# A change to a kernel

A Trainium2 kernel in raw Bass. Each change is traced through the code before it is run; then its result is given, and at the end why.

## The inputs

From the reference program:

~~~python
D_MODEL = 1024
BATCH = 1
SEQ = 256
DEPTH = 2
DEC_BATCH = 8
DEC_SEQ = 8
PAST_LEN = 2048
PAGE_SIZE = 128
N_META = 16
MIX_WIDTH = D_MODEL
POOL_WIDTH = MIX_WIDTH // 2
CONV_WIDTH = MIX_WIDTH - POOL_WIDTH
POOL_WINDOWS = (2, 4, 8, 16)
N_POOL_GROUPS = len(POOL_WINDOWS)
POOL_GROUP = POOL_WIDTH // N_POOL_GROUPS
POOL_BUF = max(POOL_WINDOWS) - 1
CONV_KERNEL = 31
CONV_BUF = CONV_KERNEL - 1
IN_COLS = POOL_WIDTH + 2 * CONV_WIDTH
D_FF = ((8 * D_MODEL // 3 + 255) // 256) * 256
N_EXPERTS = 8
TOP_K = 2
EXPERT_FF = 7 * D_MODEL // 2
N_DENSE = (DEPTH + 1) // 2
N_MOE = DEPTH // 2
RMS_EPS = 1e-6
LN_EPS = 1e-5
kernel_name = 'hybrid_pool_conformer_conv_decoder_step'
_drawn_inputs = setup_inputs
def setup_inputs(seed: int = 0) -> dict:
    key = jax.random.key(seed)
    ks = jax.random.split(key, 24)
    f32 = jnp.float32
    def nrm(k, shape, scale):
        return jax.random.normal(k, shape, f32) * scale
    return {
        'x_prompt': nrm(ks[0], (BATCH, SEQ, D_MODEL), 1.0),
        'x_sample': nrm(ks[1], (DEC_BATCH, DEC_SEQ, D_MODEL), 1.0),
        'state_pool': nrm(ks[2], (DEPTH, DEC_BATCH, POOL_BUF, POOL_WIDTH), 1.0),
        'state_conv': nrm(ks[3], (DEPTH, DEC_BATCH, CONV_BUF, CONV_WIDTH), 0.5),
        'meta_tokens': nrm(ks[4], (N_META, D_MODEL), 1.0),
        'norm1_g': 1.0 + nrm(ks[5], (DEPTH, D_MODEL), 0.02),
        'w_in': nrm(ks[6], (DEPTH, D_MODEL, IN_COLS), D_MODEL ** -0.5),
        'pool_w': nrm(ks[7], (DEPTH, N_POOL_GROUPS, POOL_GROUP, POOL_GROUP), POOL_GROUP ** -0.5),
        'pool_scale': 1.0 + nrm(ks[8], (DEPTH, POOL_WIDTH), 0.02),
        'conv_dw_w': nrm(ks[9], (DEPTH, CONV_KERNEL, CONV_WIDTH), CONV_KERNEL ** -0.5),
        'conv_dw_b': nrm(ks[10], (DEPTH, CONV_WIDTH), 0.02),
        'conv_ln_g': 1.0 + nrm(ks[11], (DEPTH, CONV_WIDTH), 0.02),
        'conv_ln_b': nrm(ks[12], (DEPTH, CONV_WIDTH), 0.02),
        'conv_pw_w': nrm(ks[13], (DEPTH, CONV_WIDTH, CONV_WIDTH), CONV_WIDTH ** -0.5),
        'w_out': nrm(ks[14], (DEPTH, MIX_WIDTH, D_MODEL), MIX_WIDTH ** -0.5),
        'norm2_g': 1.0 + nrm(ks[15], (DEPTH, D_MODEL), 0.02),
        'ffn_w_gate': nrm(ks[16], (N_DENSE, D_MODEL, D_FF), D_MODEL ** -0.5),
        'ffn_w_up': nrm(ks[17], (N_DENSE, D_MODEL, D_FF), D_MODEL ** -0.5),
        'ffn_w_down': nrm(ks[18], (N_DENSE, D_FF, D_MODEL), D_FF ** -0.5),
        'router_w': nrm(ks[19], (N_MOE, D_MODEL, N_EXPERTS), D_MODEL ** -0.5),
        'moe_w_gate': nrm(ks[20], (N_MOE, N_EXPERTS, D_MODEL, EXPERT_FF), D_MODEL ** -0.5),
        'moe_w_up': nrm(ks[21], (N_MOE, N_EXPERTS, D_MODEL, EXPERT_FF), D_MODEL ** -0.5),
        'moe_w_down': nrm(ks[22], (N_MOE, N_EXPERTS, EXPERT_FF, D_MODEL), EXPERT_FF ** -0.5),
        'final_norm_g': 1.0 + nrm(ks[23], (D_MODEL,), 0.02),
    }
def setup_inputs(seed=0):
    import zlib
    import numpy as np
    out = dict(_drawn_inputs(seed))
    spreads = {}
    factors = {}
    for name, (base, spread) in spreads.items():
        noise = np.random.default_rng([zlib.crc32(name.encode()), seed]).standard_normal(out[name].shape)
        drawn = base * np.exp(spread * noise) if base else spread * noise
        out[name] = jnp.asarray(drawn.astype(out[name].dtype))
    for name, factor in factors.items():
        out[name] = (out[name] * factor).astype(out[name].dtype)
    return out
~~~

## The kernel

This version passes the check below. Parts that the changes do not touch are left out, as marked.

~~~python
import math
from contextlib import ExitStack
import concourse.bass as bass
from concourse import mybir
F32 = mybir.dt.float32
F32R = mybir.dt.float32r
I32 = mybir.dt.int32
U32 = mybir.dt.uint32
ALU = mybir.AluOpType
ACT = mybir.ActivationFunctionType
AX = mybir.AxisListType
ds = bass.ds
P = 128
MM_BANKS = 6
RAW = 6
# ... lines 16 to 18 left out
def hybrid_trunk(nc, x_prompt, x_sample, state_pool, state_conv, meta_tokens, norm1_g, w_in, pool_w,
# ... lines 20 to 22 left out
    D = x_prompt.shape[2]
    SEQ, META = x_prompt.shape[1], meta_tokens.shape[0]
    DB, DS = x_sample.shape[0], x_sample.shape[1]
    L = w_in.shape[0]
    PW = state_pool.shape[3]
    CW = state_conv.shape[3]
    PB, CB = state_pool.shape[2], state_conv.shape[2]
    TAPS = conv_dw_w.shape[1]
# ... lines 31 to 33 left out
    KD = D // P
    TP = META + SEQ
    T = TP + DB * DS
    TT = T // 3
    KC = CW // P
    NG = PW // P
    NFT = FF // P
    WINDOWS = [2 << g for g in range(NG)]
    assert (L, KD, KC, NG, T % 3) == (2, 8, 4, 4, 0) and TT <= P
    PSEG, CSEG = PB + TP, CB + TP
# ... lines 44 to 49 stand in the diff
    Y_ORDER = (1, 0, 2, 3)
    DIAG_TAPS = SLOT // P
    VAR_AT = ((0, 1, 2), (1, 1, 5))
    WARM = (12, 10)
    PE_TAPS = (TAPS,) * len(PE_TILES)
    DIAG_PARTS = [[(0, DIAG_TAPS), (DIAG_TAPS, n)] for n in PE_TAPS]
    N_DIAG = 2 * len(PE_TILES)
    W_AT, D_AT = (0, 1, 2, 5, 6, 11), (3, 4, 7, 8, 9, 10)
    S_POOL_W, S_PW, S_OUT = 12, 13, 14
    ACT_DIAG = (0, 1, 5)
    MIX_SLOTS = 12 + N_DIAG
    DOWN_PARTS = [[6, 6, 5, 5], [6, 6, 5, 5], [8, 8, 6], [8, 8, 6]]
    FFN_BASE = MIX_SLOTS
    N_GU = 2 * (FF // 256)
    DOWN_BASE = FFN_BASE + N_GU
    MIX_BASE = [0, DOWN_BASE + sum(len(x) for x in DOWN_PARTS)]
    MOE_BASE = MIX_BASE[1] + MIX_SLOTS
# ... lines 67 to 80 left out
    GROUP = {}
# ... lines 82 to 109 left out
    with ExitStack() as ctx:
        def sem(name):
            return ctx.enter_context(nc.semaphore(name))
        def sb(name, shape, dt=F32, at=ctx):
            return at.enter_context(nc.sbuf_tensor(name, shape, dt))
# ... lines 115 to 119 left out
        ones = sb("ones", [P, P])
        before = sb("before", [P, P])
# ... lines 122 to 129 left out
        NG1, NG2, PSC, DWB, LNG, LNB = (0, KD), (16, KD), (32, NG), (40, KC), (48, KC), (56, KC)
        def col(l, which, k):
            c = which[0] + l * which[1] + k
            return params[:, c:c + 1]
        def tap(l, c, j):
            at = 64 + (l * KC + c) * TAPS + j
            return params[:, at:at + 1]
# ... lines 137 to 139 left out
        x_hi = sb("x_hi", [P, KD, T], F32R, dense)
        x_lo = sb("x_lo", [P, KD, T], F32R, dense)
# ... lines 142 to 147 left out
        y_pool = sb("y_pool", [P, NG, T], F32, mixer)
        m_hi = sb("m_hi", [P, KD, T], F32R, mixer)
        m_lo = sb("m_lo", [P, KD, T], F32R, mixer)
        pool_ext = sb("pool_ext", [P, NG, PEXT], F32, mixer)
        conv_ext = sb("conv_ext", [P, KC, CEXT], F32, mixer)
# ... lines 153 to 156 left out
        e_hi = m_hi[:, KC:, :].rearrange("p k t -> p (k t)")[:, 0:3 * CSEG].rearrange("p (c t) -> p c t", c=3)
        e_lo = m_lo[:, KC:, :].rearrange("p k t -> p (k t)")[:, 0:3 * CSEG].rearrange("p (c t) -> p c t", c=3)
# ... lines 159 to 163 left out
        first = ExitStack()
# ... lines 165 to 223 left out
        ps = ctx.enter_context(nc.psum_tensor("ps", [P, 8, 512], F32))
        SUM_BANK, TOKEN_SUMS = ps[:, 6, 0:T], ps[0:TT, 7, 0:3]
# ... lines 226 to 228 left out
        CONV_SUM = ps[:, 7, P:P + TP]
# ... lines 230 to 232 left out
        mm_done, evac = sem("mm_done"), sem("evac")
# ... lines 234 to 240 left out
        pooled, pooled_hi, pooled_lo = sem("pooled"), sem("pooled_hi"), sem("pooled_lo")
# ... lines 242 to 246 left out
        ln_centred, ln_sq = sem("ln_centred"), sem("ln_sq")
        ln_scaled, ln_act, ln_lo = sem("ln_scaled"), sem("ln_act"), sem("ln_lo")
# ... lines 249 to 290 left out
        def store_tiles(eng, half):
            cols = slice(D // 2 * half, D // 2 * (half + 1))
# ... lines 293 to 338 left out
        def pooled_at(g):
            k, hi, lo = (4 + g, x_hi, x_lo) if g in POOL_ORDER[2:] else (g - 2, m_hi, m_lo)
            return hi[:, k, :], lo[:, k, :]
# ... lines 342 to 391 left out
        def split_hi_dense(act, n):
            r, hi, lo = parts(n, slot_size(n))
            if is_diag(n):
# ... lines 395 to 402 left out
                for j in range(taps):
                    at = (l * KC + c) * TAPS + a + j
                    if k in ACT_DIAG:
                        nc.scalar.activation(hi[:, j * P:(j + 1) * P], ident[:], ACT.Copy,
                                             scale=tap_hi[:, at:at + 1].bitcast(F32)).then_inc(diag_hi_act, 1)
# ... lines 408 to 414 left out
        def split_lo_dense(dve, n):
            r, hi, lo = parts(n, slot_size(n))
# ... lines 417 to 437 left out
        def split_lo_pass(dve, p, i):
            r, hi, lo = parts(MOE_BASE + i)
# ... lines 440 to 443 left out
        def _(sp):
# ... lines 445 to 449 left out
            for n, (src, nk, ncol) in enumerate(SLOTS):
# ... lines 451 to 454 left out
                dst = raw[:, n % RAW, 0:nk * ncol].rearrange("p (k n) -> p k n", k=nk)
# ... lines 456 to 462 left out
                if FFN_BASE + RAW <= n <= FFN_BASE + RAW + CHUNKS:
                    c = n - FFN_BASE - RAW
                    for dst in ([xg_chunks[c]] if c < CHUNKS else []) + [obuf_chunks[c]]:
                        sp.dma_start(dst.rearrange("p (k n) -> p k n", k=KD),
                                     ones[:].unsqueeze(1).broadcast_to([P, KD, P])).then_inc(filled, 16)
            def load_expert(p, e):
                for j in range(NJ):
# ... lines 470 to 473 left out
                    for i, w, half, jj in todo:
# ... lines 475 to 477 left out
                        if w is moe_w_down:
                            src = we[:, (4 * jj + 2 * half) * P:(4 * jj + 2 * half + 2) * P, :]
                            src = src.rearrange("a (k p) n -> p (a k) n", p=P)
                            dst = raw_slot(n).rearrange("p (k n) -> p k n", k=2)
                        else:
                            src = we[:, 4 * half * P:4 * (half + 1) * P, 512 * jj:512 * (jj + 1)]
                            src = src.rearrange("a (k p) n -> p (a k) n", p=P)
                            dst = raw_slot(n).rearrange("p (k n) -> p k n", k=4)
                        sp.dma_start(dst, src).then_inc(landed[n % RAW], 16)
# ... lines 487 to 513 left out
        def _(pool):
            step = [0]
            def link(ins):
                step[0] += 1
                ins.then_inc(pool_step, 1)
                pool.wait_ge(pool_step, step[0])
# ... lines 520 to 544 left out
            def mixer_layer(l):
# ... lines 546 to 554 left out
                    squares(2 * l)
                else:
                    pool.wait_ge(evac, GROUP[("x", KD - 1)] + 1)
                    pool.wait_ge(taps_read, 1)
                link(nc.gpsimd.memset(pool_ext[:, :, 0:PB], 0.0))
                link(nc.gpsimd.memset(conv_ext[:, :, 0:CB], 0.0))
                pool.sem_inc(ext_zero, 1)
                for g in POOL_ORDER:
                    pool.wait_ge(evac, GROUP[("win", l, g)] + 1)
                    src, shift = pool_ext[:, g, :], 1
                    for s in range(g + 1):
                        dst = win_sum[:, s % 2, :]
                        lo = 2 * shift - 1
                        link(nc.gpsimd.tensor_tensor(dst[:, lo:PEXT], src[:, lo:PEXT],
                                                     src[:, lo - shift:PEXT - shift], ALU.add))
                        src, shift = dst, 2 * shift
                    mean, win = win_sum[:, (g + 1) % 2, :], WINDOWS[g]
                    link(nc.gpsimd.tensor_scalar(mean[:, PB:PEXT], src[:, PB:PEXT], 1.0 / win, 0.0,
                                                 ALU.mult, ALU.add))
                    link(nc.gpsimd.tensor_tensor(mean[:, PB:PB + win - 1], src[:, PB:PB + win - 1],
# ... lines 575 to 590 left out
                else:
                    pool.wait_ge(mm_done, GROUP[("pool", 1, POOL_ORDER[-1])] + 1)
# ... lines 593 to 595 left out
                for i, (dst, rows) in enumerate(state_dsts(l)):
                    pool.wait_ge(evac, GROUP[("state", l, i)] + 1)
                    pool.dma_start(dst, state_io[0:rows, i, :]).then_inc(state_stored, 16)
# ... lines 599 to 658 left out
            pool.dma_start(last_bc, last_row.rearrange("(a t) -> a t", a=1).broadcast_to([P, T])).then_inc(last_landed, 16)
# ... lines 660 to 677 left out
        def split_hi_gu(act, i, s):
            r, hi, _ = parts(FFN_BASE + s)
            act.wait_ge(landed[(FFN_BASE + s) % RAW], i * 16 + loads(FFN_BASE + s))
            act.wait_ge(mm_done, i * 12 + (GU0 + 2 * (s - SPLIT + 1)))
            nc.scalar.activation(hi, r, ACT.Copy).then_inc(hi_done, 1)
        def split_lo_gu(dve, i, s):
            r, hi, lo = parts(FFN_BASE + s)
            dve.wait_ge(hi_done, i * 6 + (FFN_BASE + s + 1))
            nc.vector.tensor_tensor(lo, r, hi.bitcast(F32), ALU.subtract).then_inc(lo_done, 1)
        @block.scalar
        def _(act):
            split_to, split_at = splitter(act, split_hi_dense)
            step = [0]
            for (at, n), w in ((NG1, norm1_g), (NG2, norm2_g), (PSC, pool_scale), (DWB, conv_dw_b),
                               (LNG, conv_ln_g), (LNB, conv_ln_b)):
# ... lines 693 to 695 left out
            def x_hi_parts(i, l, which, ks=range(KD)):
                for k in ks:
                    if k == 0:
                        act.wait_ge(evac, max(h_group(i, 0), GROUP[("params",)] + 1))
                    act.wait_ge(evac, h_group(i, k))
# ... lines 701 to 707 stand in the diff
                        flat = dump[0:TT].rearrange("p k t -> p (k t)")[:, 0:D]
                        nc.scalar.activation(flat, x_tok[:, t, :], ACT.Square, accum_out=nt[0:TT, t, 3:4]
                                             ).then_inc(x_sq_done, 1)
                    act.dma_start(rw[:], router_w[0].rearrange("(k p) e -> p k e", p=P)).then_inc(rw_landed, 16)
                    act.wait_ge(taps_read, 1)
                    nc.scalar.activation(tap_hi[:], params[:, 64:], ACT.Copy).then_inc(tap_hi_done, 1)
                split_to(b + W_AT[2])
                split_to(b + D_AT[0])
                def past_rows():
                    act.wait_ge(evac, GROUP[("past_pool", l)])
                    act.wait_ge(mm_done, GROUP[("past_pool", l)] + 1)
                    nc.scalar.activation(
                        pool_ext[:, :, PSEG:PEXT].rearrange("p g (b t) -> p g b t", b=DB)[:, :, :, 0:PB],
                        ps[:, GROUP[("past_pool", l)] % MM_BANKS, 0:NG * DB * PB].rearrange(
                            "p (g b t) -> p g b t", g=NG, b=DB), ACT.Copy).then_inc(evac, 1)
                    for i in (0, 1):
                        act.wait_ge(mm_done, GROUP[("past_conv", l, i)] + 1)
                        nc.scalar.activation(
                            conv_ext[:, 2 * i:2 * i + 2, CSEG:CEXT].rearrange("p g (b t) -> p g b t", b=DB)[:, :, :, 0:CB],
                            ps[:, GROUP[("past_conv", l, i)] % MM_BANKS, 0:2 * DB * CB].rearrange(
                                "p (g b t) -> p g b t", g=2, b=DB), ACT.Copy).then_inc(evac, 1)
# ... lines 729 to 735 stand in the diff
                def gated(half):
                    for i in (0, 1):
                        c = 2 * half + i
                        act.wait_ge(z_scaled, KC * l + c + 1)
                        nc.scalar.activation(z[:, 2 + i, :], z[:, 2 + i, :], ACT.Tanh, scale=0.5
                                             ).then_inc(tanh_done, 1)
                    act.wait_ge(ext_zero, l + 1)
                    for q, c in enumerate(PE_TILES):
                        if c // 2 == half:
                            act.wait_ge(v_done, 8 * l + 2 * c + 1)
                            nc.scalar.activation(e_hi[:, q, :], conv_ext[:, c, 0:CSEG], ACT.Copy
# ... lines 747 to 750 left out
                conv_with_bias(PE_TILES[0])
                split_to(b + D_AT[2])
                gated(1)
# ... lines 754 to 763 stand in the diff
                pooled_high(POOL_ORDER[0])
                pooled_high(POOL_ORDER[1])
                split_to(b + S_POOL_W)
                conv_with_bias(PE_TILES[2])
                split_to(b + S_PW)
                for c in range(KC):
                    act.wait_ge(ln_centred, KC * l + c + 1)
                    nc.scalar.activation(z[:, c, :], y[:, c, :], ACT.Square).then_inc(ln_sq, 1)
# ... lines 772 to 783 stand in the diff
                pooled_high(POOL_ORDER[2])
                for m in range(KC):
                    if m == KC - 1:
                        pooled_high(POOL_ORDER[3])
                    m_high(("pw", l, m), NG + m, 1.0)
                for g in POOL_ORDER[2:]:
                    m_high(("pool", l, g), g, col(l, PSC, g))
# ... lines 791 to 796 left out
            nc.scalar.activation(w_hi[:, 0, 0:half], raw[:, 0, 0:half], ACT.Copy).then_inc(half_hi_done, 1)
            for k in range(KD // 2, KD):
                act.wait_ge(evac, GROUP[("x", k)])
                act.wait_ge(mm_done, GROUP[("x", k)] + 1)
                nc.scalar.activation(h[:, k, :], ps[:, GROUP[("x", k)] % MM_BANKS, 0:T], ACT.Copy).then_inc(evac, 1)
            x_hi_parts(0, 0, NG1, range(KD // 2))
            act.wait_ge(landed[0], 16)
            nc.scalar.activation(w_hi[:, 0, half:SLOT], raw[:, 0, half:SLOT], ACT.Copy).then_inc(hi_done, 1)
# ... lines 805 to 807 left out
            def gate_up(i, uu, split):
                u = i * 3 + uu
                split(2 * uu + 2)
                for x in (0, 1):
                    act.wait_ge(gate_scaled, u * 2 + (x + 1))
                    nc.scalar.activation(gs[:, x, :], gs[:, x, :], ACT.Silu).then_inc(silu_done, 1)
# ... lines 814 to 839 left out
            for t in range(3):
                act.wait_ge(mm_done, GROUP[("htok", t, 1)] + 1)
# ... lines 842 to 845 left out
            for t in range(3):
                act.wait_ge(hn_done, 3 + t + 1)
                nc.scalar.activation(hs[:, t, :], hn[:, t, :], ACT.Copy, scale=nt[0:TT, t, 1:2]).then_inc(hn_scaled, 1)
# ... lines 849 to 854 left out
            def out_copy(p):
                act.wait_ge(d_done, p + 1)
                act.wait_ge(o_stored, p * 16 + 16)
                for i in (0, 1):
                    nc.scalar.activation(o[:, 512 * i:512 * (i + 1)], D_[:, i, :], ACT.Copy).then_inc(o_done, 1)
            def expert_pass(p):
                def after(i):
                    for j in range(NJ):
                        c = p * NJ + j
                        if i == gate_slot(j) + 1:
                            act.wait_ge(g_done, c + 1)
                            act.wait_ge(e_f, c + 1)
                            nc.scalar.activation(act_s[:], G_, ACT.Silu).then_inc(e_silu, 1)
# ... lines 868 to 890 left out
            for i in (0, 1):
                if i:
                    act.wait_ge(d_done, n_pass + 1)
                nc.scalar.activation(o_hi[:, 512 * i:512 * (i + 1)], D_[:, i, :], ACT.Copy).then_inc(o_hi_done, 1)
# ... lines 895 to 898 left out
        def _(dve):
            split_to, split_at = splitter(dve, split_lo_dense)
            step = [0]
            def link(ins):
                step[0] += 1
                ins.then_inc(dve_step, 1)
                dve.wait_ge(dve_step, step[0])
            def bank(name):
                return ps[:, GROUP[name] % MM_BANKS, :]
            def made(name):
                dve.wait_ge(mm_done, GROUP[name] + 1)
# ... lines 910 to 943 left out
            for k in range(KD // 2):
                made(("x", k))
                nc.vector.tensor_copy(h[:, k, :], bank(("x", k))[:, 0:T]).then_inc(evac, 1)
            made(("params",))
            nc.vector.tensor_copy(params[:, 0:64], bank(("params",))[:, 0:64]).then_inc(evac, 1)
# ... lines 949 to 955 left out
            nc.vector.tensor_tensor(w_lo[:, 0, half:SLOT], raw[:, 0, half:SLOT], w_hi[:, 0, half:SLOT].bitcast(F32),
                                    ALU.subtract).then_inc(lo_done, 1)
# ... lines 958 to 960 left out
            def copy_states(l):
                for i, (_, rows) in enumerate(state_dsts(l)):
# ... lines 963 to 978 stand in the diff
                    prod_s = scratch[:].rearrange("p k t -> p (k t)")[:, T:T + HB * DS * TAPS].rearrange(
                        "p (b t j) -> p b t j", b=HB, t=DS)
                    for i in (0, 1):
                        past = samples(conv_ext[:, c, CSEG:CEXT])[:, HB * i:HB * (i + 1), :]
                        windows = bass.AP(past.tensor, past.offset, [*past.ap[0:2], [1, DS], [1, TAPS]])
                        link(nc.vector.tensor_tensor(prod_s, windows, taps, ALU.mult))
                        out = y[:, c, TP + HB * DS * i:TP + HB * DS * (i + 1)]
                        link(nc.vector.tensor_reduce(out.rearrange("p (b t) -> p b t", b=HB), prod_s, AX.X, ALU.add))
                    link(nc.vector.tensor_scalar(y[:, c, TP:T], y[:, c, TP:T], col(l, DWB, c), None, ALU.add))
# ... lines 988 to 1017 left out
                def gated(half):
# ... lines 1019 to 1027 left out
                    for q, c in enumerate(PE_TILES):
                        if c // 2 == half:
                            dve.wait_ge(e_hi_done, len(PE_TILES) * l + q + 1)
                            nc.vector.tensor_tensor(e_lo[:, q, :], conv_ext[:, c, 0:CSEG], e_hi[:, q, :].bitcast(F32),
                                                    ALU.subtract).then_inc(e_lo_done, 1)
# ... lines 1033 to 1054 left out
                dve.wait_ge(evac, GROUP[("conv", l, PE_TILES[0])] + 1)
# ... lines 1056 to 1062 left out
                conv_prompt(DVE_TILE, range(9, TAPS))
                dve.sem_inc(y_ready, 2)
                split_to(b + D_AT[5])
# ... lines 1066 to 1077 stand in the diff
                conv_samples(PE_TILES[2])
                dve.sem_inc(y_ready, 1)
                n = b + W_AT[5]
                r, hi, lo = parts(n)
                half = SLOT // 2
                def low_half(i, ready):
                    cols = slice(half * i, half * (i + 1))
                    nc.vector.tensor_tensor(lo[:, cols], r[:, cols], hi[:, cols].bitcast(F32), ALU.subtract).then_inc(ready, 1)
                split_to(n - 1)
                dve.wait_ge(hi_done, n + 1)
# ... lines 1088 to 1095 stand in the diff
                dve.sem_inc(sums_read, 1)
                split_to(b + S_PW)
                for g in POOL_ORDER[:2]:
                    pooled_low(g)
                rstd_by_token(("var", l), CW, 1e-5)
# ... lines 1101 to 1111 stand in the diff
                    m_low(("pool", l, g), g, col(l, PSC, g))
                split_to(b + S_OUT)
                pooled_low(POOL_ORDER[2])
                for m in range(KC):
                    if m == KC - 1:
                        pooled_low(POOL_ORDER[3])
                    m_low(("pw", l, m), NG + m)
                for g in POOL_ORDER[2:]:
                    m_low(("pool", l, g), g, col(l, PSC, g))
                split_to(b + S_OUT + 1)
                for s in range(4):
# ... lines 1123 to 1129 stand in the diff
                    if l == 1 and m == HALF_DONE[0]:
                        for t in range(3):
                            made(("htok", t, 0))
                            nc.vector.tensor_copy(yt[:, t, 0:512], bank(("htok", t, 0))[0:TT, :]).then_inc(evac, 1)
# ... lines 1134 to 1142 left out
                    if l == 0 and s == 1:
                        dve.wait_ge(rw_landed, 16)
                        for k in range(KD):
                            nc.vector.tensor_scalar(rwg[:, k, :], rw[:, k, :], col(1, NG2, k), None, ALU.mult).then_inc(rwg_done, 1)
# ... lines 1147 to 1151 left out
            def gate_up(i, uu, split):
                u = i * 3 + uu
                split(2 * uu + 2)
                for x in (0, 1):
                    dve.wait_ge(mm_done, u * 4 + (GU0 + x + 1))
# ... lines 1157 to 1160 left out
                for x in (0, 1):
                    dve.wait_ge(mm_done, u * 4 + (GU0 + x + 3))
# ... lines 1163 to 1179 left out
            for c, ks in enumerate(DOWN_PARTS):
# ... lines 1181 to 1185 left out
                for i in (0, 1):
# ... lines 1187 to 1189 left out
                    nc.vector.tensor_tensor(hh, hh, bank(name)[:, 0:T], ALU.add).then_inc(evac, 1)
# ... lines 1191 to 1311 left out
            def out_low(i):
                dve.wait_ge(o_hi_done, i + 1)
                cols = slice(512 * i, 512 * (i + 1))
# ... lines 1315 to 1324 left out
            for i in (0, 1):
                for t in range(3):
                    dve.wait_ge(last_done, 3 * i + t + 1)
                    cols = yt[:, t, 512 * i:512 * (i + 1)]
# ... lines 1329 to 1333 left out
            for t in range(3):
                for i in (0, 1):
                    cols = slice(512 * i, 512 * (i + 1))
# ... lines 1337 to 1339 left out
        def _(pe):
            def bank(name):
                return ps[:, GROUP[name] % MM_BANKS, :]
            def group(name):
                q = GROUP[name]
                if q >= MM_BANKS:
                    pe.wait_ge(evac, q - MM_BANKS + 1)
                return ps[:, q % MM_BANKS, :]
            def mm3(out, a_hi, a_lo, b_hi, b_lo, start, stop):
                nc.tensor.matmul(out, a_hi, b_hi, start=start, stop=False)
                nc.tensor.matmul(out, a_hi, b_lo, start=False, stop=False)
                return nc.tensor.matmul(out, a_lo, b_hi, start=False, stop=stop)
            def dense_slot(n, ncol):
                size = slot_size(n)
                _, hi, lo = parts(n, size)
                return (x.rearrange("p (k n) -> p k n", n=ncol) for x in (hi, lo))
            def sums(name, rhs, ready, count):
# ... lines 1357 to 1359 left out
                for c, x in enumerate(rhs):
                    pe.wait_ge(ready, count(c))
                    ins = nc.tensor.matmul(SUM_BANK, ones[:], x, start=(c == 0), stop=(c == len(rhs) - 1))
                ins.then_inc(sums_done, 1)
            def token_sums(name, x, ready, count):
                if SUMS[name]:
                    pe.wait_ge(sums_read, SUMS[name])
                pe.wait_ge(ready, count)
# ... lines 1368 to 1371 left out
            def spread(name, n):
                pe.wait_ge(sums_read, SUMS[name])
                pe.wait_ge(factors_done, n)
                nc.tensor.matmul(SUM_BANK, ones[0:TT, :], spread_in, start=True, stop=True).then_inc(sums_done, 1)
# ... lines 1376 to 1382 left out
            for k in range(KD):
                if k == KD // 2:
                    pe.wait_ge(par_landed, 16 * 6)
                    out = group(("params",))
                    nc.tensor.transpose(out[:, 0:64], par_rows[:], ident[0:64, 0:64]).then_inc(mm_done, 1)
                out = group(("x", k))
                for t in range(3):
# ... lines 1390 to 1396 stand in the diff
                for k in range(nk):
                    if k_ready:
                        k_ready(k)
# ... lines 1400 to 1406 stand in the diff
                pe.wait_ge(lo_done, n + 1)
            def turn_states(l):
                pe.wait_ge(packed, l + 1)
                srcs = [lambda g: z[:, g, 0:DB * PB],
# ... lines 1411 to 1413 left out
                        lambda g: conv_ext[:, g, CSEG - CB:CSEG]]
                for i, (_, rows) in enumerate(state_dsts(l)):
                    out = group(("state", l, i))
                    for g in range(NG):
# ... lines 1418 to 1424 stand in the diff
                    for i in halves:
                        ready = (lambda k: pe.wait_ge(x_lo_done, KD * 2 * l + k + 1)) if s == 0 and i == 0 else None
                        project(("win", l, 2 * WIN_ORDER[s] + i), n, i, 256, ready, between)
                if l == 0:
                    outs = [group(("win", 0, 2 * WIN_ORDER[0] + i)) for i in (0, 1)]
                    hi, lo = dense_slot(0, 256)
                    for q in (0, 1):
# ... lines 1432 to 1435 left out
                        for i in (0, 1):
                            cols = slice(P * i, P * (i + 1))
# ... lines 1438 to 1441 left out
                            if q:
                                ins.then_inc(mm_done, 1)
# ... lines 1444 to 1462 left out
                ins.then_inc(mm_done, 1)
                for i in (0, 1):
# ... lines 1465 to 1471 left out
                    ins.then_inc(mm_done, 1)
                w_in_slot(2)
                def mean_of(c):
# ... lines 1475 to 1481 stand in the diff
                for q, c in enumerate(PE_TILES):
                    if q == 1:
                        w_in_slot(3)
                        w_in_slot(4)
                    out = group(("conv", l, c))
                    pe.wait_ge(e_lo_done, len(PE_TILES) * l + q + 1)
                    for k, (first, end) in enumerate(DIAG_PARTS[q]):
                        n = b + D_AT[2 * q + k]
                        diag_taps += end - first
                        if 2 * q + k in ACT_DIAG:
                            hi_taps[0] += end - first
                            pe.wait_ge(diag_hi_act, hi_taps[0])
                        else:
                            hi_slots[0] += 1
                            pe.wait_ge(diag_hi_dve, hi_slots[0])
# ... lines 1497 to 1511 stand in the diff
                ins.then_inc(sums_done, 1)
                def square_sums():
                    pe.wait_ge(sums_read, SUMS[("var", l)])
                    for c in range(KC):
                        pe.wait_ge(ln_sq, KC * l + c + 1)
                        for t in range(3):
                            ins = nc.tensor.matmul(TOKEN_SUMS[:, t:t + 1], z[:, c, TT * t:TT * (t + 1)], ones[:, 0:1],
# ... lines 1519 to 1522 left out
                hi, lo = dense_slot(n, 256)
                for q in (0, 1):
# ... lines 1525 to 1528 left out
                    for i in (0, 1):
                        cols = slice(P * i, P * (i + 1))
                        for k in range(q * KD // 2, (q + 1) * KD // 2):
# ... lines 1532 to 1535 left out
                            ins = mm3(outs[i][:, 0:T], hi[:, k, cols], lo[:, k, cols], x_hi[:, k, :], x_lo[:, k, :],
                                      k == 0, k == KD - 1)
                        if q:
                            ins.then_inc(mm_done, 1)
                split_ready(b + S_POOL_W)
                for g in POOL_ORDER[:2]:
                    pool_map(g)
# ... lines 1543 to 1549 stand in the diff
                    pe.wait_ge(evac, GROUP[("wout", 1, k)] + 1)
                    if k == 0:
                        pe.wait_ge(rwg_done, KD)
                        pe.wait_ge(sums_read, SUMS[("spread var", 1)] + 1)
                    for t in range(3):
                        ins = nc.tensor.matmul(ps[0:TT, 6, NE * t:NE * (t + 1)], h[:, k, TT * t:TT * (t + 1)],
                                               rwg[:, k, :], start=(k == 0 and t == 0), stop=(k == KD - 1 and t == 2))
                    return ins
                for s in range(4):
                    split_ready(b + S_OUT + s)
                    hi, lo = dense_slot(b + S_OUT + s, 256)
                    for i in (0, 1):
                        out = group(("wout", l, 2 * s + i))
                        for k in M_ORDER:
# ... lines 1564 to 1570 stand in the diff
                    if l == 1 and s:
                        for k in (m - 3, m - 2):
                            logits(k)
# ... lines 1574 to 1578 left out
                    if l == 1 and m in HALF_DONE:
                        i = HALF_DONE.index(m)
                        for t in range(3):
# ... lines 1582 to 1585 left out
                            ins.then_inc(mm_done, 1)
# ... lines 1587 to 1591 left out
            def gate_up(i, uu):
                u = i * 3 + uu
                for s in (0, 1):
                    pe.wait_ge(lo_done, u * 2 + (FFN_BASE + s + 1))
                    hi, lo = dense_slot(FFN_BASE + 2 * uu + s, 256)
                    for x in (0, 1):
                        pe.wait_ge(evac, u * 4 + (GU0 + 2 * s + x - MM_BANKS + 1))
                        for k in range(KD):
                            cols = slice(P * x, P * (x + 1))
                            ins = mm3(gu_bank(uu, 2 * s + x), hi[:, k, cols], lo[:, k, cols], x_hi[:, k, :], x_lo[:, k, :],
                                      k == 0, k == KD - 1)
                        ins.then_inc(mm_done, 1)
# ... lines 1604 to 1609 left out
            for c, ks in enumerate(DOWN_PARTS):
                outs = [group(("down", 2 * c + i)) for i in (0, 1)]
                k0 = 0
                for part, nk in enumerate(ks):
                    split_ready(n)
                    hi, lo = dense_slot(n, 256)
                    pe.wait_ge(f_lo_done, min(k0 + nk, NFT))
                    for i in (0, 1):
                        for k in range(nk):
                            cols = slice(P * i, P * (i + 1))
                            ins = mm3(outs[i][:, 0:T], hi[:, k, cols], lo[:, k, cols], f_hi[:, k0 + k, :], f_lo[:, k0 + k, :],
                                      k0 + k == 0, k0 + k == NFT - 1)
                        if part == len(ks) - 1:
                            ins.then_inc(mm_done, 1)
# ... lines 1624 to 1649 left out
            def expert_pass(p):
# ... lines 1651 to 1656 left out
                def hidden(j, slot0, out, done):
                    for half in (0, 1):
# ... lines 1659 to 1662 left out
                        _, hi, lo = (x.rearrange("p (k n) -> p k n", k=4) for x in parts(MOE_BASE + i))
# ... lines 1664 to 1669 left out
                def down(j):
# ... lines 1671 to 1673 left out
                    for half in (0, 1):
                        i = down_slot(j) + half
                        pe.wait_ge(lo_done, p * ES + (MOE_BASE + i + 1))
                        _, hi, lo = (x.rearrange("p (k n) -> p k n", k=2) for x in parts(MOE_BASE + i))
                        last = j == NJ - 1 and half
                        for k, d in ([(k, d) for d in (0, 1) for k in (0, 1)] if last else
                                     [(k, d) for k in (0, 1) for d in (0, 1)]):
                            cols = slice(512 * d, 512 * (d + 1))
# ... lines 1682 to 1711 left out
            for i in (0, 1):
                pe.wait_ge(o_lo_done, i + 1)
                for t in range(3):
                    out = LAST_BANKS[3 * i + t][0:TT, :]
                    cols = slice(512 * i, 512 * (i + 1))
# ... lines 1717 to 1743 left out
~~~

## The check

Each version is built for the chip and then run in the instruction-level simulator with its race detector on. The run must end, and the outputs must be finite and agree with the reference within bounds. A version can fail by a data race, a semaphore race, a deadlock, NaN or inf, wrong values, a read of memory that it has not written, or a refusal by the build. The simulator fills memory that was never written with NaN and refuses most reads of bytes that still belong to an earlier tile.

## Change 1, to the kernel above

~~~diff
--- before.py
+++ after.py
@@ -44,6 +44,7 @@
     PS1, CS1 = PB + DS, CB + DS
     PEXT, CEXT = PSEG + DB * PS1, CSEG + DB * CS1
     HB = DB // 2
+    DEAD = (0, META)
     WIN_ORDER = [2, 4, 3, 5, 1, 0]
     POOL_ORDER = (2, 3, 0, 1)
     PE_TILES, DVE_TILE = (0, 2, 3), 1
@@ -701,7 +702,7 @@
                     nc.scalar.activation(x_hi[:, k, :], h[:, k, :], ACT.Copy, scale=col(l, which, k)
                                          ).then_inc(x_hi_done, 1)
             def mixer_layer(l):
-                b = MIX_BASE[l]
+                b, live = MIX_BASE[l], slice(DEAD[l], T)
                 if l == 0:
                     split_to(b + W_AT[1])
                     for t, dump in enumerate((y, z, scratch)):
@@ -729,7 +730,7 @@
                 def conv_with_bias(c):
                     act.wait_ge(evac, GROUP[("conv", l, c)])
                     act.wait_ge(mm_done, GROUP[("conv", l, c)] + 1)
-                    nc.scalar.activation(y[:, c, 0:TP], ps[:, GROUP[("conv", l, c)] % MM_BANKS, 0:TP], ACT.Identity,
+                    nc.scalar.activation(y[:, c, DEAD[l]:TP], ps[:, GROUP[("conv", l, c)] % MM_BANKS, DEAD[l]:TP], ACT.Identity,
                                          bias=col(l, DWB, c)).then_inc(y_prompt_ready, 1)
                     act.wait_ge(y_prompt_ready, len(PE_TILES) * l + PE_TILES.index(c) + 1)
                     act.sem_inc(evac, 1)
@@ -754,10 +755,10 @@
                 def pooled_high(g):
                     q = POOL_ORDER.index(g)
                     act.wait_ge(pooled, NG * l + q + 1)
-                    nc.scalar.activation(pooled_at(g)[0], y_pool[:, g, :], ACT.Copy).then_inc(pooled_hi, 1)
+                    nc.scalar.activation(pooled_at(g)[0][:, live], y_pool[:, g, live], ACT.Copy).then_inc(pooled_hi, 1)
                 def m_high(name, k, scale):
                     act.wait_ge(mm_done, GROUP[name] + 1)
-                    nc.scalar.activation(m_hi[:, k, :], ps[:, GROUP[name] % MM_BANKS, 0:T], ACT.Copy, scale=scale
+                    nc.scalar.activation(m_hi[:, k, live], ps[:, GROUP[name] % MM_BANKS, live], ACT.Copy, scale=scale
                                          ).then_inc(m_hi_done, 1)
                 split_to(b + D_AT[5])
                 conv_with_bias(PE_TILES[1])
@@ -772,12 +773,12 @@
                 for c in range(KC):
                     act.wait_ge(ln_scaled, KC * l + c + 1)
                     step[0] += 1
-                    nc.scalar.activation(z[:, c, :], y[:, c, :], ACT.Silu, scale=col(l, LNG, c), bias=col(l, LNB, c)
+                    nc.scalar.activation(z[:, c, live], y[:, c, live], ACT.Silu, scale=col(l, LNG, c), bias=col(l, LNB, c)
                                          ).then_inc(act_step, 1)
                     act.wait_ge(act_step, step[0])
                     if c == 0:
                         act.wait_ge(mm_done, GROUP[("win", l, 2 * WIN_ORDER[-1] + 1)] + 1)
-                    nc.scalar.activation(x_hi[:, c, :], z[:, c, :], ACT.Copy).then_inc(ln_act, 1)
+                    nc.scalar.activation(x_hi[:, c, live], z[:, c, live], ACT.Copy).then_inc(ln_act, 1)
                 for g in POOL_ORDER[:2]:
                     m_high(("pool", l, g), g, col(l, PSC, g))
                 split_to(b + S_OUT)
@@ -963,16 +964,16 @@
                     made(("state", l, i))
                     nc.vector.tensor_copy(state_io[0:rows, i, :], bank(("state", l, i))[0:rows, :]).then_inc(evac, 1)
             def mixer_layer(l):
-                b = MIX_BASE[l]
+                b, live = MIX_BASE[l], slice(DEAD[l], T)
                 def conv_prompt(c, taps):
-                    src, dst = conv_ext[:, c], y[:, c, 0:TP]
+                    src, dst, part = conv_ext[:, c], y[:, c, DEAD[l]:TP], CONV_SUM[:, DEAD[l]:TP]
                     for j in taps:
+                        window = src[:, DEAD[l] + j:j + TP]
                         if j == 0:
-                            link(nc.vector.tensor_scalar(CONV_SUM, src[:, j:j + TP], tap(l, c, j), col(l, DWB, c),
-                                                         ALU.mult, ALU.add))
+                            link(nc.vector.tensor_scalar(part, window, tap(l, c, j), col(l, DWB, c), ALU.mult, ALU.add))
                         else:
-                            link(nc.vector.scalar_tensor_tensor(CONV_SUM if j < TAPS - 1 else dst, src[:, j:j + TP],
-                                                                tap(l, c, j), CONV_SUM, ALU.mult, ALU.add))
+                            link(nc.vector.scalar_tensor_tensor(part if j < TAPS - 1 else dst, window, tap(l, c, j), part,
+                                                                ALU.mult, ALU.add))
                 def conv_samples(c):
                     at = 64 + (l * KC + c) * TAPS
                     taps = params[:, at:at + TAPS].unsqueeze(1).unsqueeze(1).broadcast_to([P, HB, DS, TAPS])
@@ -1066,12 +1067,13 @@
                 def pooled_low(g):
                     hi, lo = pooled_at(g)
                     dve.wait_ge(pooled_hi, NG * l + POOL_ORDER.index(g) + 1)
-                    nc.vector.tensor_tensor(lo, y_pool[:, g, :], hi.bitcast(F32), ALU.subtract).then_inc(pooled_lo, 1)
+                    nc.vector.tensor_tensor(lo[:, live], y_pool[:, g, live], hi[:, live].bitcast(F32), ALU.subtract
+                                            ).then_inc(pooled_lo, 1)
                 def m_low(name, k, scale=None):
                     dve.wait_ge(m_hi_done, KD * l + M_ORDER.index(k) + 1)
-                    src, hi = bank(name)[:, 0:T], m_hi[:, k, :].bitcast(F32)
-                    ins = (nc.vector.tensor_tensor(m_lo[:, k, :], src, hi, ALU.subtract) if scale is None else
-                           nc.vector.scalar_tensor_tensor(m_lo[:, k, :], src, scale, hi, ALU.mult, ALU.subtract))
+                    src, hi = bank(name)[:, live], m_hi[:, k, live].bitcast(F32)
+                    ins = (nc.vector.tensor_tensor(m_lo[:, k, live], src, hi, ALU.subtract) if scale is None else
+                           nc.vector.scalar_tensor_tensor(m_lo[:, k, live], src, scale, hi, ALU.mult, ALU.subtract))
                     ins.then_inc(evac, 1)
                 conv_samples(PE_TILES[1])
                 dve.sem_inc(y_ready, 1)
@@ -1088,8 +1090,8 @@
                 low_half(0, pool_half_lo)
                 dve.wait_ge(sums_done, SUMS[("mean", l)] + 1)
                 for c in range(KC):
-                    nc.vector.scalar_tensor_tensor(y[:, c, :], SUM_BANK, -1.0 / CW, y[:, c, :], ALU.mult, ALU.add
-                                                   ).then_inc(ln_centred, 1)
+                    nc.vector.scalar_tensor_tensor(y[:, c, live], SUM_BANK[:, live], -1.0 / CW, y[:, c, live],
+                                                   ALU.mult, ALU.add).then_inc(ln_centred, 1)
                 low_half(1, lo_done)
                 split_at[0] = n + 1
                 dve.wait_ge(ln_centred, KC * (l + 1))
@@ -1101,11 +1103,11 @@
                 pool_in(5, 0)
                 dve.wait_ge(sums_done, SUMS[("spread var", l)] + 1)
                 for c in range(KC):
-                    nc.vector.tensor_tensor(y[:, c, :], y[:, c, :], SUM_BANK, ALU.mult).then_inc(ln_scaled, 1)
+                    nc.vector.tensor_tensor(y[:, c, live], y[:, c, live], SUM_BANK[:, live], ALU.mult).then_inc(ln_scaled, 1)
                 pool_in(5, 1)
                 for c in range(KC):
                     dve.wait_ge(ln_act, KC * l + c + 1)
-                    nc.vector.tensor_tensor(x_lo[:, c, :], z[:, c, :], x_hi[:, c, :].bitcast(F32), ALU.subtract
+                    nc.vector.tensor_tensor(x_lo[:, c, live], z[:, c, live], x_hi[:, c, live].bitcast(F32), ALU.subtract
                                             ).then_inc(ln_lo, 1)
                 dve.sem_inc(sums_read, 1)
                 for g in POOL_ORDER[:2]:
@@ -1123,7 +1125,7 @@
                     for i in (0, 1):
                         m = 2 * s + i
                         made(("wout", l, m))
-                        nc.vector.tensor_tensor(h[:, m, :], h[:, m, :], bank(("wout", l, m))[:, 0:T], ALU.add
+                        nc.vector.tensor_tensor(h[:, m, live], h[:, m, live], bank(("wout", l, m))[:, live], ALU.add
                                                 ).then_inc(evac, 1)
                     if l == 1 and m == STATE_AFTER:
                         copy_states(1)
@@ -1390,7 +1392,7 @@
                     ins = nc.tensor.transpose(out[:, TT * t:TT * (t + 1)], x_tok[:, t, P * k:P * (k + 1)], ident[0:TT, 0:TT])
                 ins.then_inc(mm_done, 1)
             keep_busy(WARM[1])
-            def project(name_of, n, i, ncol, k_ready, between=None):
+            def project(name_of, n, i, ncol, k_ready, between=None, live=slice(0, T)):
                 out = group(name_of)
                 hi, lo = dense_slot(n, ncol)
                 nk = slot_size(n) // ncol
@@ -1400,7 +1402,7 @@
                     if between:
                         between(k)
                     cols = slice(P * i, P * (i + 1))
-                    ins = mm3(out[:, 0:T], hi[:, k, cols], lo[:, k, cols], x_hi[:, k, :], x_lo[:, k, :],
+                    ins = mm3(out[:, live], hi[:, k, cols], lo[:, k, cols], x_hi[:, k, live], x_lo[:, k, live],
                               k == 0, k == nk - 1)
                 ins.then_inc(mm_done, 1)
             def split_ready(n):
@@ -1418,7 +1420,7 @@
                         ins = nc.tensor.transpose(out[0:rows, P * g:P * (g + 1)], srcs[i](g), ident[:])
                     ins.then_inc(mm_done, 1)
             def mixer_layer(l):
-                b = MIX_BASE[l]
+                b, live = MIX_BASE[l], slice(DEAD[l], T)
                 def w_in_slot(s, halves=(0, 1), between=None):
                     n = b + W_AT[s]
                     split_ready(n)
@@ -1475,7 +1477,8 @@
                     pe.wait_ge(y_ready, KC * l + Y_ORDER.index(c) + 1)
                     if c in PE_TILES:
                         pe.wait_ge(y_prompt_ready, len(PE_TILES) * l + PE_TILES.index(c) + 1)
-                    return nc.tensor.matmul(SUM_BANK, ones[:], y[:, c, :], start=(c == Y_ORDER[0]), stop=(c == Y_ORDER[-1]))
+                    return nc.tensor.matmul(SUM_BANK[:, live], ones[:], y[:, c, live], start=(c == Y_ORDER[0]),
+                                            stop=(c == Y_ORDER[-1]))
                 hi_taps = [sum(z - a for k, (a, z) in enumerate(sum(DIAG_PARTS, [])) if k in ACT_DIAG) * l]
                 hi_slots = [(N_DIAG - len(ACT_DIAG)) * l]
                 diag_taps = sum(PE_TAPS) * l
@@ -1497,15 +1500,16 @@
                         pe.wait_ge(diag_lo_done, diag_taps)
                         hi, lo = dense_slot(n, P)
                         for j in range(first, end):
-                            ins = mm3(out[:, 0:TP], hi[:, j - first, :], lo[:, j - first, :], e_hi[:, q, j:j + TP],
-                                      e_lo[:, q, j:j + TP], j == 0, j == PE_TAPS[q] - 1)
+                            cols = slice(DEAD[l] + j, j + TP)
+                            ins = mm3(out[:, DEAD[l]:TP], hi[:, j - first, :], lo[:, j - first, :], e_hi[:, q, cols],
+                                      e_lo[:, q, cols], j == 0, j == PE_TAPS[q] - 1)
                         ins.then_inc(mm_done if k else w_used, 1)
                 def pool_map(g):
                     out = group(("pool", l, g))
                     hi, lo = dense_slot(b + S_POOL_W, P)
                     pe.wait_ge(pooled_lo, NG * l + POOL_ORDER.index(g) + 1)
                     x = pooled_at(g)
-                    mm3(out[:, 0:T], hi[:, g, :], lo[:, g, :], x[0], x[1], True, True).then_inc(mm_done, 1)
+                    mm3(out[:, live], hi[:, g, :], lo[:, g, :], x[0][:, live], x[1][:, live], True, True).then_inc(mm_done, 1)
                 pe.wait_ge(sums_read, SUMS[("mean", l)])
                 for c in Y_ORDER:
                     ins = mean_of(c)
@@ -1543,7 +1547,7 @@
                 split_ready(b + S_PW)
                 for m in range(KC):
                     ready = (lambda k: pe.wait_ge(ln_lo, KC * l + k + 1)) if m == 0 else None
-                    project(("pw", l, m), b + S_PW, m, CW, ready)
+                    project(("pw", l, m), b + S_PW, m, CW, ready, live=live)
                 for g in POOL_ORDER[2:]:
                     pool_map(g)
                 def logits(k):
@@ -1564,7 +1568,7 @@
                             if s == 0 and i == 0:
                                 pe.wait_ge(evac, GROUP[("pool", l, k) if k < NG else ("pw", l, k - NG)] + 1)
                             cols = slice(P * i, P * (i + 1))
-                            ins = mm3(out[:, 0:T], hi[:, k, cols], lo[:, k, cols], m_hi[:, k, :], m_lo[:, k, :],
+                            ins = mm3(out[:, live], hi[:, k, cols], lo[:, k, cols], m_hi[:, k, live], m_lo[:, k, live],
                                       k == M_ORDER[0], k == M_ORDER[-1])
                         ins.then_inc(mm_done, 1)
                     m = 2 * s + 1
~~~

### Trace

1. The hunks in order.
- Setup: `DEAD = (0, META)`, so layer 0 trims nothing and layer 1 trims 16 columns.
- ACT: `live`, the bias evacuation of `conv` banks into `y`, `pooled_high`, `m_high`, and Silu into `z` plus its copy to `x_hi`.
- DVE: `conv_prompt` (bank 7, `CONV_SUM`), `pooled_low`, `m_low`, centring, scaling, `x_lo`, and the residual add into `h`.
- PE: `project` gains `live`, passed only by `pw`. `mean_of`, the diagonal convolution, `pool_map` and `wout` are trimmed.
- No semaphore count, loop bound, slot or allocation changes.

2. Shapes. META=16, SEQ=256, so TP=272. DB*DS=64, so T=336 and TT=112. Layer 0 has `live`=0:336 and `DEAD[0]`=0, so every changed expression reduces to the old one. Layer 1 has `live`=16:336 (320 columns), and the prompt part is 16:272 (256 columns). The rest concerns layer 1.

3. Is it valid arithmetic to leave columns 0:16 out? A prompt token at column 16 depends on meta tokens through causal windows, so the projected inputs must still cover the meta columns. `w_in_slot` calls `project(("win", ...), n, i, 256, ready, between)` with six positional arguments, so `live` keeps `slice(0, T)`. `x_hi_parts` still writes `x_hi[:, k, :]`. The e_hi copy covers `conv_ext[:, c, 0:CSEG]`, and Pool still forms `mean[:, PB:PEXT]` whole. The windows keep their history. After the mixing step, the norms, projections and residual act per column.

4. Diagonal convolution on PE. CSEG = 30+272 = 302. For j=0, `cols` is 16:272; for j=15, 31:287; for j=30, 46:302. Each has 256 columns and ends inside `e_hi`. The output `out[:, 16:272]` has 256 columns. Old output column t read source t+j; now column 16 reads source 16+j, which is the same pairing. The start flag remains on j==0 of the first product, over the same columns as all later products. Bank size is 512 fp32, so there is no crossing.

5. Its reader: ACT reads `ps[:, bank, DEAD[l]:TP]` into `y[:, c, DEAD[l]:TP]`. That is 16:272 on both sides, exactly what PE wrote. The order `mm_done`, then `y_prompt_ready`, then `act.sem_inc(evac, 1)` is unchanged.

6. DVE tile 1. `part` is `CONV_SUM[:, 16:272]`, physical columns 144 to 399 of bank 7. `window` is `src[:, 16+j : j+272]`, 256 wide: j=0 gives 16:272, j=9 gives 25:281, j=30 gives 46:302. j=0 writes `part`, each middle tap reads and writes it, and j=30 writes `dst`=`y[:, 1, 16:272]`. Each goes through `link`, which waits on completion, so the same-engine read after write is covered. One PSUM tensor input per instruction keeps within the rule for VectorE in the Trainium skill's PSUM page. Later calls such as `conv_prompt(DVE_TILE, range(9, TAPS))` form the same `part`.

7. Means. PE writes `SUM_BANK[:, live]` from `y[:, c, live]`: columns 16:272 come from steps 5 and 6, and 272:336 from `conv_samples`, which is untouched. Four matmuls in `Y_ORDER` (1,0,2,3) start at c=1 and stop at c=3. Centring reads `SUM_BANK[:, live]` only. No printed reader touches columns 0:16 of bank 6 between the two.

8. The untrimmed reader in between: `nc.scalar.activation(z[:, c, :], y[:, c, :], ACT.Square)` still reads columns 0:16 of `y` in layer 1, which nobody writes in that layer before it. Are those bytes unwritten? Layer 0 wrote all of `y`: convolution 0:272, samples 272:336, then centring and scaling over 0:336. So they were written. If a dense-phase tensor shares the address, the bytes are its data; the allocation lines of `y` and of the dense feed-forward tensors are left out. Either way they are previously written bytes, and computed activations would be finite.

9. Can the stale columns spread? `square_sums` uses `z[:, c, TT*t:TT*(t+1)]` as the stationary operand with `ones[:, 0:1]`, so token p of third t gets its own sum in row p. Stale columns 0:16 affect only rows 0:15 of t=0. `rstd_by_token(("var", l), CW, 1e-5)` adds an epsilon to a nonnegative sum, so its factor is finite. `spread` contracts 112 rows of `spread_in` with ones; how `spread_in` is filled is left out, but with finite factors an off-diagonal zero stays zero. The factor of a dead token then reaches only its own column, and the scaling reads `SUM_BANK[:, live]`.

10. Is the stale read a race? The last printed layer-0 writer of `y` is the DVE scaling, whose `ln_scaled` ACT waited for before its layer-0 Silu. If FFN data aliases it, ACT waits for `ln_centred` of layer 1, which DVE raises long after its own FFN work. ACT's own earlier writes lie behind PE's down products and DVE's subsequent evacuation. In the next direction, no printed line writes `y` columns 0:16 again in this layer. No new unordered pair appears.

11. LN activation. Silu reads `y[:, c, 16:336]`, writes the same range of `z`, waits on `act_step`, and then copies to `x_hi[:, c, live]`. DVE writes `x_lo[:, c, live]` after `ln_act`. `project` for `pw` reads exactly 16:336 of both into `out[:, 16:336]`. The k==0 start and k==nk-1 stop flags cover the same range. The full Square of `z` was finished and read earlier.

12. Pooled path. `pooled_at(g)` returns `[P, T]` views; ACT writes 16:336 of hi, DVE 16:336 of lo, and `pool_map` reads 16:336 of both. `m_high` and `m_low` read bank columns 16:336 and write `m_hi`, `m_lo` there, both with source and destination 320 wide. `wout` reads only those columns. The waits `pooled_lo`, `m_hi_done` and `evac` keep one increment per instruction.

13. Residual: `h[:, m, live]` adds `bank[:, live]`. Columns 0:16 of `h` keep their finite layer-1 input. The router `logits(k)` and token transposes read `h` in full, so meta tokens get routed by a different but finite vector. Does that disturb real tokens? Expert math acts per row; placement uses counts, and the handling of pass counts is left out, so its independence of meta routing cannot be seen whole. `expert_pass(p)` and `n_pass` point to passes over gathered tokens rather than dropped tokens. Which rows `store_tiles` writes is also left out; sizes suggest that the output has SEQ prompt rows without meta.

14. Legality. Slices start at 16 fp32, byte 64, aligned. Matmul widths 320 and 256 stay below 512. Partition starts do not change. Names: `live` is bound in each of the ACT, DVE and PE `mixer_layer` functions, and as an argument in `project`; `part` and `window` are local. States in layer 1 read `pool_ext` and `conv_ext`, which are whole.

15. Weighing. The riskiest access is Square's full read of `y` columns 0:16 in layer 1. It is closed by layer 0's full-width writes and by the trimmed scaling `SUM_BANK[:, live]`, with the contents of any overlay left as a small doubt. The second doubt is meta routing and final row selection in unseen lines. All printed producer and consumer ranges agree, so the forecast is that the version passes.

Verdict before the run: it passes the check (chance of passing: 88 in 100).

### Result

The version read memory that it had not written, or went out of bounds.

~~~text
RuntimeError: Attempt to read data for sbuf tensor y (id: 33) accessed memory that's potentially conflicting with
  - f_lo (line 115, 
~~~

## Trying a fix

The message, which is cut after `f_lo`, reports a read of `y` over bytes that now belong to `f_lo`. Step 8 meets the reader, `nc.scalar.activation(z[:, c, :], y[:, c, :], ACT.Square)`, but wrongly clears it: layer 0's writes of `y` do not count once the feed-forward tensor has taken the bytes. In layer 1 `conv_with_bias`, `conv_prompt` and centring write `y` only from column 16, so Square's columns 0:16 are still `f_lo`. The trimmed centring and convolution lines set this off. Trimming Square alone would leave `square_sums`, which reads `z` from column 0, without fresh squares, and its rows feed the contraction over `spread_in`. So columns 0:16 of `y` need one defined, finite value before `ln_centred`. A zero fill on VectorE supplies it and keeps every trim.

~~~diff
--- before.py
+++ after.py
@@ -1090,4 +1090,6 @@
                 low_half(0, pool_half_lo)
                 dve.wait_ge(sums_done, SUMS[("mean", l)] + 1)
+                if DEAD[l]:
+                    link(nc.vector.memset(y[:, :, 0:DEAD[l]], 0.0))
                 for c in range(KC):
                     nc.vector.scalar_tensor_tensor(y[:, c, live], SUM_BANK[:, live], -1.0 / CW, y[:, c, live],
~~~

The fill is complete, through `link`, before any layer-1 `ln_centred` increment, so Square reads zeros of `y` and writes all of `z`. The dead tokens' sums are 0 and the epsilon keeps their factors finite. The fill follows VectorE's evacuation of the down products, so `f_lo` has no pending reader. One more `dve_step` count is a risk only if a left-out line waits on an absolute value. Another stale read in left-out lines remains possible; a pass is likely. Chance of passing: 83 in 100.

The patched version passed the check.

The run confirms that defined values in columns 0 to 15 of `y` close the refused read, and the extra `dve_step` count broke nothing; the patched version was not run on a chip. The message names the two tensors and not the reading instruction; the Square is the only printed instruction that reads those columns of `y` in layer 1. The patch cures the fault and keeps every trim. It adds one VectorE fill, with its wait, between the mean sums and centring.

## Why change 1 failed

The deciding rule is the check's own: most reads of bytes that still belong to an earlier tile are refused, whatever finite values they hold. Before the change, the full-width convolution writes gave `y` fresh columns 0 to 15 in each layer before the Square read them.

On a chip the printed code indicates no harm (not run). `f_lo` leftovers should be finite, each token has its own sum in `TOKEN_SUMS`, and scaling reads only `SUM_BANK[:, live]`. How `spread_in` is filled is left out.

The trace in hindsight. Step 8 went wrong. It found the exact read, then closed it with "Either way they are previously written bytes, and computed activations would be finite". It had just allowed that another tensor might share the address. Finiteness was tested; ownership was not, although the check says that most reads of an earlier tile's bytes are refused. Step 15 repeated the error by citing "layer 0's full-width writes", which lie on the far side of the feed-forward phase.

The printed code showed the gap in the writes, the full-width Square, and allocations through separate stacks such as `dense` and `mixer`, a sign of reused space. The overlay of `y` with `f_lo` itself is not printed, so the failure could be suspected strongly but not proved. Step 10 likewise treated the overlay as a question of ordering alone. Step 11's "Square of `z`" is loose wording; the Square reads `y` and writes `z`. Step 14 is incomplete: `turn_states` also reads `z`, and the lines that fill it for the states are left out.

To carry over. When a change trims the writes of a buffer in a later layer, list every reader that still takes the full width, and count a write from before another phase used the same bytes as no write at all. That the leftovers are finite and unused does not satisfy this check.
